# A change to a kernel

A Trainium2 kernel in raw Bass. Each change is traced through the code before it is run; then its result is given, and at the end why.

## The inputs

From the reference program:

~~~python
D_MODEL = 1024
BATCH = 1
SEQ = 512
DEPTH = 2
CTX_LEN = 256
GRID_W = 64
HEAD_DIM = 64
N_HEADS = D_MODEL // HEAD_DIM
CONV_CH = D_MODEL // 2
FOURIER_CH = D_MODEL // 2
FOURIER_GROUP = 64
CONV_WIDTH = 3
WIN_ROWS = 8
WIN_COLS = 16
D_FF = 4 * D_MODEL
N_MOD = 6
EPS = 1e-6
N_META = 16
BLOCK = 128
META_PAD = BLOCK - N_META
ROPE_THETA = 10000.0
NORM_EPS = 1e-6
NEG_INF = -1e30
SWA_HEADS = D_MODEL // (2 * HEAD_DIM)
SWA_KV_HEADS = SWA_HEADS // 4
SWA_GROUP = SWA_HEADS // SWA_KV_HEADS
SWA_WINDOW = 128
SWA_WIDTH = SWA_HEADS * HEAD_DIM
SWA_KV_WIDTH = SWA_KV_HEADS * HEAD_DIM
CONV_CHANNELS = D_MODEL // 2
CONV_WIDTH_2 = 31
CONV_LN_EPS = 1e-5
SB_HEADS = D_MODEL // HEAD_DIM
SB_WIDTH = SB_HEADS * HEAD_DIM
AB_SPLITS = (SWA_WIDTH, SWA_KV_WIDTH, SWA_KV_WIDTH, SWA_WIDTH, 2 * CONV_CHANNELS, CONV_CHANNELS)
AB_IN = sum(AB_SPLITS)
AB_MIX = SWA_WIDTH + CONV_CHANNELS
SB_SPLITS = (SB_WIDTH, SB_WIDTH, SB_WIDTH, SB_WIDTH)
SB_IN = sum(SB_SPLITS)
def setup_inputs(seed=0):
    out = dict(first_inputs(seed))
    for name, value in second_inputs(seed + 1).items():
        if name != "x":
            out[name + "_2"] = value
    return out
def setup_inputs(seed=0):
    import zlib
    import numpy as np
    out = dict(_drawn_inputs(seed))
    spreads = {}
    factors = {'norm_mix_g': 3.977,
     'norm_mlp_g': 17.908,
     'na_q_g': 200.0,
     'na_k_g': 200.0,
     'na_rpb': 200.0,
     'ab_sinks_2': 200.0,
     'ab_conv_ln_b_2': 200.0,
     'meta_tokens_2': 5.068,
     'ab_pre_norm_2': 40.083,
     'ab_conv_b_2': 64.0,
     'ab_conv_ln_g_2': 64.0,
     'ab_post_norm_2': 64.0,
     'sb_pre_norm_2': 56.862,
     'sb_post_norm_2': 64.0,
     'ctx': 6.788,
     'c_ctx': 6.223,
     'na_w_qkv': 5.338,
     'na_w_out': 5.375}
    for name, (base, spread) in spreads.items():
        noise = np.random.default_rng([zlib.crc32(name.encode()), seed]).standard_normal(out[name].shape)
        drawn = base * np.exp(spread * noise) if base else spread * noise
        out[name] = __import__('jax').numpy.asarray(drawn.astype(out[name].dtype))
    for name, factor in factors.items():
        out[name] = (out[name] * factor).astype(out[name].dtype)
    return out
~~~

## The kernel

This version passes the check below. Parts that the changes do not touch are left out, as marked.

~~~python
from contextlib import ExitStack
import numpy as np
import concourse.bass as bass
from concourse import mybir
F32 = mybir.dt.float32
F32R = mybir.dt.float32r
ALU = mybir.AluOpType
ACT = mybir.ActivationFunctionType
AX_X = mybir.AxisListType.X
P = 128
D = 1024
KT_D = D // P
NX = 512
NC = 256
NM = 16
N1 = NX + NC
N2 = NX + NM
HD = 64
# ... lines 19 to 30 left out
SW = 776
# ... lines 32 to 107 left out
TILE = {key: i for i, key in enumerate(TILES)}
# ... lines 109 to 113 left out
def _groups():
# ... lines 115 to 159 left out
        for c in range(1, CHUNKS):
            up(layer, c)
            down(layer, c - 1)
        down(layer, CHUNKS - 1)
    norm(1)
    mlp(0)
    norm(2)
    for i in range(16):
# ... lines 168 to 177 stand in the diff
    mlp(1)
    norm(4)
    for i in range(22):
        g(("in3", i))
        if i == 14:
            g("v3")
        if 9 <= i < 14:
            g(("rot", i - 9))
# ... lines 186 to 200 left out
GROUP = {key: i for i, key in enumerate(GROUPS)}
SIDE_SLOT = ("q", "k0", "k1", "g")
SIDE = [(kind, m) for m in range(KT_D) for kind in (SIDE_SLOT if m + 1 < KT_D else ("g",))]
SIDE_AT = {key: i for i, key in enumerate(SIDE)}
SIDE_BANK = 7
NH = (NX + NM) // 2
# ... lines 207 to 209 left out
SW_AT = {key: i for i, key in enumerate(SW_ITEMS)}
# ... lines 211 to 241 left out
def _con():
    at = 0
    for name, n in (("ident", P), ("mean", P), ("lnmean", P), ("headmean", P), ("rot", P), ("namask", 96),
# ... lines 245 to 254 left out
def build(nc, stream, xT, ctxT, metaT, vecs, consts, d64, ropes, rpb, out):
    with ExitStack() as ctx:
        def sb(name, shape, dt=F32, scope=ctx):
            return scope.enter_context(nc.sbuf_tensor(name, shape, dt))
        def sem(name):
            return ctx.enter_context(nc.semaphore(name))
# ... lines 261 to 266 left out
        S = sb("S", [P, 4 * SW])
# ... lines 268 to 275 left out
        S0, S1, S2, S3 = (S[:, i * SW:(i + 1) * SW] for i in range(4))
# ... lines 277 to 279 left out
        def c_(name):
            at, width = CON[name]
            return con[:, at:at + width]
        with ExitStack() as s:
            HH1 = sb("HH1", [P, KT_D, N1], F32R, s)
            with ExitStack() as s2:
                sb("below_first_rows", [P, 4, N1], F32, s2)
                first_rows = sb("first_rows", [P, 4, 512], F32, s2)
            HL1 = sb("HL1", [P, KT_D, N1], F32R, s)
            with ExitStack() as s2:
                ADA0 = sb("ADA0", [P, ADA_FIRST, TW], F32, s2)
            with ExitStack() as s2:
                sb("below_ring", [P, 4, N1], F32, s2)
                ring0 = sb("ring0", [P, 2, TW], F32, s2)
            GH1 = sb("GH1", [P, KT_D, N1], F32R, s)
            with ExitStack() as s2:
                sb("below_rows", [P, 4, N1], F32, s2)
                ada_acc0 = sb("ada_acc0", [P, 4, 512], F32, s2)
            GL1 = sb("GL1", [P, KT_D, N1], F32R, s)
            with ExitStack() as s2:
                ada_acc1 = sb("ada_acc1", [P, 4, 512], F32, s2)
                ring1 = sb("ring1", [P, 2, TW], F32, s2)
            FT = sb("FT", [P, 4, N1], F32, s)
            sb("beside_ada", [P, ADA_FIRST * TW - 2 * KT_D * N1 - 4 * N1], F32, s)
            D64 = sb("D64", [P, 2 * P], F32, s)
            cond = sb("cond", [P, KT_D, 32], F32, s)
            ada_rows = sb("ada_rows", [P, 512], F32, s)
        with ExitStack() as s:
            with ExitStack() as s2:
                QT1 = sb("QT1", [P, KT_D, NX], F32, s2)
            OH2 = sb("OH2", [P, KT_D, NX], F32R, s)
            with ExitStack() as s2:
# ... lines 312 to 317 stand in the diff
                HL2 = sb("HL2", [P, KT_D, N1], F32R, s2)
            V1s = sb("V1s", [P, 3, D], F32, s)
            QS1 = sb("QS1", [P, 2, 2, NX], F32R, s)
            KS1 = sb("KS1", [P, 2, 2, N1], F32R, s)
            NAP = sb("NAP", [P, 3, 2, 512], F32, s)
            NAPT = sb("NAPT", [P, 2, 2, 512], F32, s)
        with ExitStack() as s:
            HH3 = sb("HH3", [P, KT_D, NX], F32R, s)
# ... lines 326 to 328 left out
        with ExitStack() as s:
# ... lines 330 to 350 left out
        with ExitStack() as s:
            with ExitStack() as s2:
                HH5 = sb("HH5", [P, KT_D, N2], F32R, s2)
                HL5 = sb("HL5", [P, KT_D, N2], F32R, s2)
# ... lines 355 to 367 left out
        def pair(g):
            q, kind = g % 4, GROUPS[g][0]
            flat = ps[:, 2 * q:2 * q + 2, :].rearrange("p b n -> p (b n)")
            half2 = kind in ("in3", "rot", "out3", "k4")
            return flat[:, 512 - N2 // 2:512 + N2 // 2] if half2 else flat
# ... lines 373 to 411 left out
        def sem(name):
            return ctx.enter_context(nc.semaphore(name))
# ... lines 414 to 430 left out
        ps_full = sems("ps_full", 4)
        ps_free = sems("ps_free", 4)
# ... lines 433 to 445 left out
        zpad_set = sem("zpad_set")
        z_done = sem("z_done")
        conv_step = sem("conv_step")
        ay_done = sem("ay_done")
        mix_hi = sem("mix_hi")
        mix_ready = sem("mix_ready")
        u_hi = sem("u_hi")
        hid_hi = sem("hid_hi")
# ... lines 454 to 459 stand in the diff
        qk_hi = sem("qk_hi")
        qk_lo = sem("qk_lo")
        side_full = sem("side_full")
        side_hi = sem("side_hi")
        side_free = sem("side_free")
        v_shift = sem("v_shift")
        bias_in = sems("bias_in", 2)
        bias_done = sem("bias_done")
# ... lines 468 to 518 left out
        def turn(index, q=None, step=0):
            return index // 4 if q is None else index // 4 + (step // 4) * q
        def tile_turn(n, q=None, step=0):
            return turn(n - ADA_ALL, q, step)
# ... lines 523 to 533 left out
        def wait_x(eng, r, j):
# ... lines 535 to 538 left out
            else:
                eng.wait_ge(ps_free[X_GROUP[r](j) % 4], turn(X_GROUP[r](j)) + 1)
# ... lines 541 to 564 left out
        def last_group(n):
# ... lines 566 to 572 left out
            if kind in ("q1", "k1"):
                return GROUP["qk1", i + 8 * (kind == "k1")]
# ... lines 575 to 577 left out
        def _(sp):
# ... lines 579 to 586 left out
            def load_weights(n):
# ... lines 588 to 591 left out
                if n == ADA_IN1:
                    g = GROUP["dft1", 5]
                    sp.wait_ge(ps_full[g % 4], turn(g) + 1)
# ... lines 595 to 635 left out
            for w in range(4):
                for t in range(6):
                    g = GROUP["v1", w, t]
                    sp.wait_ge(ps_free[g % 4], turn(g) + 1)
# ... lines 640 to 655 left out
        def _(pool):
            def split(n):
                slot = n % 4
                pool.wait_ge(hi_done[slot], tile_turn(n) + 1)
                nc.gpsimd.tensor_tensor(WL[:, slot, :], raw[:, slot, :], WH[:, slot, :].bitcast(F32),
                                        ALU.subtract).then_inc(lo_done[slot], 1)
# ... lines 662 to 675 left out
            def rotate(i):
                g = GROUP["rot", i]
                pool.wait_ge(ps_full[g % 4], turn(g) + 1)
# ... lines 679 to 681 left out
                pool.wait_ge(ps_free[g % 4], turn(g) + 1)
# ... lines 683 to 723 left out
        def _(act):
            AHEAD = 3
            def upper(n, q=None, st=0, sg=0):
                slot = n % 4
                act.wait_ge(raw_loaded[slot], 16 * tile_turn(n, q, st) + 16)
                if n >= ADA_ALL + 4:
# ... lines 730 to 737 left out
                    else:
                        g = last_group(n - 4)
                        act.wait_ge(ps_full[g % 4], turn(g, q, sg) + 1)
                nc.scalar.activation(WH[:, slot, :], raw[:, slot, :], ACT.Copy).then_inc(hi_done[slot], 1)
# ... lines 742 to 744 left out
            def full(g, q=None, sg=0):
                act.wait_ge(ps_full[g % 4], turn(g, q, sg) + 1)
            def free(g, q=None, sg=0):
                act.wait_ge(ps_free[g % 4], turn(g, q, sg) + 1)
            act.wait_ge(const_in, 32)
            nc.scalar.activation(sig_c[:], v("cond"), ACT.Sigmoid).then_inc(cond_sig, 1)
            nc.scalar.activation(ROOT[:, 0:1], c_("eps"), ACT.Sqrt)
            def root(g, n):
                full(g)
                for rows, a, b in token_parts(n):
                    ins = nc.scalar.activation(ROOT[0:rows, a:b], pair(g)[0:rows, a:b], ACT.Sqrt, bias=c_("eps")[0:rows])
                ins.then_inc(ps_free[g % 4], 1)
            def square(r, j):
# ... lines 758 to 761 left out
                dst = (S0, S1)[j % 2] if j else S2
                nc.scalar.activation(dst[:, 0:n], XT[:, j, 0:n], ACT.Square).then_inc(sq_done, 1)
            def norm(r, squared=0, after_squares=lambda: None):
# ... lines 765 to 770 left out
                for j in range(KT_D):
                    act.wait_ge(tn_done, KT_D * r + j + 1)
                    t = (S0, S1)[j % 2]
                    if NORM_MOD[r] is None:
                        nc.scalar.activation(hh[:, j, 0:n], t[:, 0:n], ACT.Copy).then_inc(h_hi, 1)
# ... lines 776 to 785 left out
            for i in range(16):
                ahead(TILE["in1", i])
                g = GROUP["in1", i]
                if i < 4:
                    full(g)
                    nc.scalar.activation(FT[:, i, :], pair(g)[:, 0:N1], ACT.Copy).then_inc(ps_free[g % 4], 1)
                elif i % 3 == 1:
                    j = (i - 4) // 3
                    full(g)
# ... lines 795 to 798 left out
                    nc.scalar.activation(S0[:, 0:N1], pair(g)[:, 0:N1], ACT.Copy).then_inc(ps_free[g % 4], 1)
                if i >= 4 and i % 3 == 0:
                    j = (i - 4) // 3
                    act.wait_ge(ay_done, j + 1)
                    nc.scalar.activation(GH1[:, j, :], S3[:, 0:N1], ACT.Copy).then_inc(mix_hi, 1)
            for t in range(6):
                g = GROUP["dft1", t]
                full(g)
                nc.scalar.activation(HH1[:].rearrange("p j n -> p (j n)")[:, t * TW:(t + 1) * TW], pair(g),
                                     ACT.Copy).then_inc(u_hi, 1)
            for i in range(4):
                ahead(TILE["dft", i])
            Y1 = (S0, S1, S2, S3)
            def dft_upper(j):
                act.wait_ge(dft_out, j + 1)
                nc.scalar.activation(GH1[:, 4 + j, :], Y1[j][:, 0:N1], ACT.Copy).then_inc(mix_hi, 1)
            for j in range(4):
                act.wait_ge(dft_x, j + 1)
                nc.scalar.activation(Y1[j][:, NX // 2:NX], pair(GROUP["dft2", j])[:, NX // 2:NX], ACT.Copy).then_inc(dft_even, 1)
            for j in range(4):
                g = GROUP["dft2", j]
                full(g)
                nc.scalar.activation(Y1[j][:, NX + NC // 2:N1], pair(g)[:, NX + NC // 2:N1], ACT.Copy).then_inc(dft_even, 1)
# ... lines 822 to 829 left out
            def mlp_up(layer, c, q):
                n, st, sg = MLP_N[layer], MLP_T[layer], MLP_G[layer]
                for i in range(4):
                    ahead(TILE["up", layer, c, i], q, st, sg)
                    g = GROUP["up", layer, c, i]
                    full(g, q, sg)
# ... lines 836 to 840 left out
                    free(g, q, sg)
# ... lines 842 to 850 left out
            def qk_root(i):
                g, n = GROUP["qksum", i], NX if i < 8 else N1
                if i:
                    act.wait_ge(qk_done, i)
                nc.scalar.activation(S3[:, 0:n], pair(g)[:, 0:n], ACT.Sqrt, bias=c_("eps")).then_inc(ps_free[g % 4], 1)
            for i in range(16):
                n = NX if i < 8 else N1
                ahead(TILE["q1" if i < 8 else "k1", i % 8])
                g = GROUP["qk1", i]
                full(g)
                if i == 0:
                    act.wait_ge(h_ready, 3 * KT_D)
                if i >= 2:
                    act.wait_ge(qk_done, i - 1)
                nc.scalar.activation((S0, S1)[i % 2][:, 0:n], pair(g)[:, 0:n], ACT.Copy).then_inc(raw_copied, 1)
# ... lines 866 to 875 stand in the diff
                    g = GROUP["v1", w, t]
                    full(g)
# ... lines 878 to 883 stand in the diff
                nc.scalar.activation(QS1[:, m % 2, 0, :], QT1[:, m, :], ACT.Copy).then_inc(qk_hi, 1)
            def k_upper(m):
                nc.scalar.activation(KS1[:, m % 2, 0, :], KT1[:, m, :], ACT.Copy).then_inc(qk_hi, 1)
            def na_exps(k):
                act.wait_ge(nmx_done, k + 1)
                if k >= 3:
                    act.wait_ge(pt_full, k - 2)
# ... lines 891 to 893 left out
            def na_pt(k):
# ... lines 895 to 897 left out
                nc.scalar.activation(NAPT[:, k % 2], ps[:, 4:6, :], ACT.Copy).then_inc(pt_done, 1)
            def na_out(m):
                act.wait_ge(o_full, 4 * m + 4)
                nc.scalar.activation(OH2[:, m, :], ps[:, 6 + m % 2, :], ACT.Copy).then_inc(o_hi, 1)
# ... lines 902 to 927 left out
            def ln_root(h):
                act.wait_ge(sw_sfull, SW_AT["ln1", h] + 1)
                nc.scalar.activation(LN_ROOT[:, h * NH:(h + 1) * NH], ps[:, SIDE_BANK, 0:NH], ACT.Sqrt, bias=c_("lneps"))\
# ... lines 931 to 935 left out
            def ln_upper():
                act.wait_ge(ln_c, 4)
                for j in range(4):
                    nc.scalar.activation(CH[:, j, :], CV[:, j, :], ACT.Copy).then_inc(c_hi, 1)
            def pw_upper(m):
                act.wait_ge(sw_sfree, SW_AT["pw", m, 1] + 1)
                nc.scalar.activation(HH4[:, 4 + m, :], SGB[:, m, :], ACT.Copy).then_inc(mix_hi, 1)
            nc.scalar.activation(SWM[:, 0:P], c_("ident"), ACT.Copy).then_inc(mask_r, 1)
            nc.scalar.activation(SWM[:, P:3 * P], c_("swamask"), ACT.Copy).then_inc(mask_r, 1)
            for i in range(22):
                ahead(TILE["in3", i])
                g = GROUP["in3", i]
                if i in (8, 9, 10, 11, 12, 13):
                    full(g)
# ... lines 950 to 953 left out
                    nc.scalar.activation((S0, S1)[i % 2][:, 0:N2], pair(g)[:, 0:N2], ACT.Copy,
                                         scale=HD ** -0.5 if 9 <= i < 13 else 1.0).then_inc(ps_free[g % 4], 1)
                    if i == 12:
                        act.wait_ge(rope_done, 1)
                        nc.scalar.activation(KR[64:128, 1, :], KR[0:64, 0, :], ACT.Copy).then_inc(kr_swapped, 1)
                        nc.scalar.activation(KR[0:64, 1, :], KR[64:128, 0, :], ACT.Copy).then_inc(kr_swapped, 1)
                elif i >= 14:
                    full(g)
                    dst = SGA[:, i - 14, :] if i < 18 else SGB[:, i - 18, :]
                    nc.scalar.activation(dst, pair(g)[:, 0:N2], ACT.Silu).then_inc(ps_free[g % 4], 1)
                elif i % 2 == 0:
                    full(g)
# ... lines 966 to 968 left out
                    if n >= 2:
                        free(GATE_USE[n - 2])
                    nc.scalar.activation((S2, S3)[n % 2][:, 0:N2], pair(g)[:, 0:N2], ACT.Sigmoid).then_inc(ps_free[g % 4], 1)
                if i == 14:
                    g = GROUP["v3"]
                    full(g)
                    nc.scalar.activation(V3[:, 0:4, :].rearrange("p t n -> p (t n)"), pair(g)[:, 0:NX], ACT.Copy)
                    nc.scalar.activation(V3[:, 4, :], pair(g)[:, NX:NX + P], ACT.Identity, scale=c_("meta"))
                    nc.scalar.activation(V3m[:], pair(g)[0:NM, NX + P:NX + 2 * P], ACT.Copy).then_inc(ps_free[g % 4], 1)
# ... lines 978 to 995 left out
            def sw_pt(k):
# ... lines 997 to 1001 left out
                nc.scalar.activation(SW_PT[k % 2][0:q, :, 0:n], ps[0:q, 4:6, 0:n], ACT.Copy).then_inc(sw_ptd, 1)
            def sw_upper(b):
                at = slice(b * P, min(b * P + P, N2))
                act.wait_ge(sw_gated, b + 1)
                nc.scalar.activation(HH4[:, 0:4, at], QR[:, :, at], ACT.Copy).then_inc(sw_ahi, 1)
# ... lines 1007 to 1028 left out
            def post(layer):
# ... lines 1030 to 1033 left out
                for m in range(KT_D):
# ... lines 1035 to 1037 left out
                    nc.scalar.activation(y[:, m, 0:n], pair(g)[:, 0:n], ACT.Copy).then_inc(ps_free[g % 4], 1)
# ... lines 1039 to 1051 left out
            nc.scalar.activation(QS4[:, 0, 0, :], pair(GROUP["q4", 0])[:, 0:NX], ACT.Copy, scale=HD ** -0.5).then_inc(qk_hi, 1)
            full(GROUP["k4", 0])
            nc.scalar.activation(KS4[:, 0, 0, :], pair(GROUP["k4", 0]), ACT.Copy).then_inc(qk_hi, 1)
            for w in range(4):
                ahead(TILE["v4", 2 * w])
                for t in range(5):
                    g = GROUP["v4", w, t]
                    full(g)
                    to, of = V4[:, t, 256 * w:256 * w + 256], pair(g)[:, 0:256]
                    if t < 4:
                        nc.scalar.activation(to, of, ACT.Copy).then_inc(ps_free[g % 4], 1)
                    else:
                        nc.scalar.activation(to, of, ACT.Identity, scale=c_("meta")).then_inc(ps_free[g % 4], 1)
# ... lines 1065 to 1075 left out
            def sb_pt(k):
# ... lines 1077 to 1082 left out
                if b:
                    nc.scalar.activation(pt[:, 0:w + P], ps[:, 4 + e, 0:w + P], ACT.Copy).then_inc(pt_done, 2)
                else:
                    nc.scalar.activation(pt[:, 0:w], ps[:, 4 + e, 0:w], ACT.Copy).then_inc(pt_done, 1)
                    nc.scalar.activation(pt[:, w:w + P], sb_meta(k), ACT.Copy).then_inc(pt_done, 1)
            def sb_out(m):
                act.wait_ge(o_gated, m + 1)
                nc.scalar.activation(OH5[:, m, :], GO4[:], ACT.Copy).then_inc(o_hi, 1)
# ... lines 1091 to 1128 left out
        def _(dve):
            def full(g, q=None, sg=0):
                dve.wait_ge(ps_full[g % 4], turn(g, q, sg) + 1)
            def free(g, q=None, sg=0):
                dve.wait_ge(ps_free[g % 4], turn(g, q, sg) + 1)
# ... lines 1134 to 1141 left out
            def ada_products(n, q=None):
                layer, quad, kk, both, to, step = ada_tile(n)
# ... lines 1144 to 1168 left out
            def ada_cols(layer, b, q=None):
# ... lines 1170 to 1174 left out
                for h in range(2):
# ... lines 1176 to 1178 left out
                    if layer == 0:
                        to, by = (x.rearrange("p (u x e) -> p x u e", u=2, x=4)[:, 2 * h:2 * h + 2] for x in columns(32 + 16 * b, 0, 16))
# ... lines 1181 to 1184 left out
                    to, by = (x.rearrange("p (x e) -> p x e", x=2) for x in columns(8 * b + 4 * h, 8, 4))
                    nc.vector.tensor_tensor(to, sums[:, :, 0:2], by, ALU.add)
                    to, by = (x.rearrange("p (u x e) -> p x u e", u=2, x=4)[:, 2 * h:2 * h + 2, :, 0] for x in columns(32 + 16 * b, 16, 16))
                    nc.vector.tensor_tensor(to, sums[:, :, 2:4], by, ALU.add).then_inc(ps_free[g % 4], 1)
# ... lines 1189 to 1193 left out
            def first_cols(i):
# ... lines 1195 to 1197 left out
                to, bias = (x.rearrange("p (h s c) -> p h s c", h=2, s=2)[:, :, i, :] for x in (mod[0][:, 0:32], vec[:, at:at + 32]))
# ... lines 1199 to 1205 left out
            def norm_sum(r, j):
# ... lines 1207 to 1210 left out
                nc.vector.tensor_tensor(S2[:, 0:n], S2[:, 0:n], (S0, S1)[j % 2][:, 0:n], ALU.add).then_inc(sq_used, 1)
# ... lines 1212 to 1216 left out
            def norm(r):
# ... lines 1218 to 1233 left out
                def lower(j):
# ... lines 1235 to 1246 left out
                    nc.vector.scalar_tensor_tensor(o, i, mod_col(layer, sec, j, 0), h.bitcast(F32), ALU.add,
                                                   ALU.subtract).then_inc(h_ready, 1)
# ... lines 1249 to 1273 left out
            def x_update(g, m, layer, sec, n, q=None, sg=0, order=False):
                full(g, q, sg)
# ... lines 1276 to 1302 left out
            for i in range(16):
                g = GROUP["in1", i]
                j = (i - 4) // 3
                if i >= 4 and i % 3 == 2:
                    full(g)
                    free(GROUP["in1", i - 1])
# ... lines 1309 to 1317 left out
                    nc.vector.tensor_scalar(S2[:, 0:w], S1[:, 2:w + 2], v("conv3", j), None, ALU.mult)\
                      .then_inc(conv_step, 1)
                    for tap in (1, 2):
                        dve.wait_ge(conv_step, 3 * j + tap)
                        nc.vector.scalar_tensor_tensor(S2[:, 0:w], S1[:, 2 - tap:w + 2 - tap], v("conv3", 4 * tap + j),
                                                       S2[:, 0:w], ALU.mult, ALU.add).then_inc(conv_step, 1)
                if i >= 4 and i % 3 == 0:
                    full(g)
# ... lines 1326 to 1328 left out
                    nc.vector.tensor_tensor(S3[:, 0:NX], pair(g)[:, 0:NX], S2[:, 0:NX], ALU.mult)
                    nc.vector.tensor_tensor(S3[:, NX:N1], pair(g)[:, NX:N1], S2[:, NX + 1:N1 + 1], ALU.mult)\
# ... lines 1331 to 1334 left out
                    nc.vector.tensor_tensor(GL1[:, j, :], S3[:, 0:N1], GH1[:, j, :].bitcast(F32), ALU.subtract)\
# ... lines 1336 to 1343 left out
            for t in range(6):
# ... lines 1345 to 1347 left out
                nc.vector.tensor_tensor(HL1[:].rearrange("p j n -> p (j n)")[:, at], pair(g),
                                        HH1[:].rearrange("p j n -> p (j n)")[:, at].bitcast(F32), ALU.subtract)\
# ... lines 1350 to 1353 left out
            def dft_lower(j):
                dve.wait_ge(mix_hi, 4 + j + 1)
                nc.vector.tensor_tensor(GL1[:, 4 + j, :], Y1[j][:, 0:N1], GH1[:, 4 + j, :].bitcast(F32), ALU.subtract)\
                  .then_inc(dft_ready, 1)
                nc.vector.sem_inc(ps_free[GROUP["dft2", j] % 4], 1)
            def sum_and_difference(y, at, n, u):
                lo, hi = slice(at, at + n), slice(at + n, at + 2 * n)
                nc.vector.tensor_tensor(y[:, lo], u[:, lo], y[:, hi], ALU.add)
                return nc.vector.tensor_tensor(y[:, hi], u[:, lo], y[:, hi], ALU.subtract)
            Y1 = (S0, S1, S2, S3)
# ... lines 1364 to 1375 left out
            def mlp_up(layer, c, q):
                n = MLP_N[layer]
                hh, hl = hid(layer, c)
                for i in range(4):
# ... lines 1380 to 1382 left out
                    free(g, q, MLP_G[layer])
                    t, s = (S0, S1)[i % 2][:, 0:n], (S2, S3)[i % 2][:, 0:n]
# ... lines 1385 to 1387 left out
                    nc.vector.tensor_tensor(hl[:, i, 0:n], s, hh[:, i, 0:n].bitcast(F32), ALU.subtract)\
# ... lines 1389 to 1406 left out
            norm(2)
            def qk_norm(i):
                n = NX if i < 8 else N1
                g = GROUP["qksum", i]
                free(g)
                nc.vector.reciprocal(S3[:, 0:n], S3[:, 0:n]).then_inc(qk_rstd, 1)
                dve.wait_ge(qk_rstd, i + 1)
                dve.wait_ge(raw_copied, i + 1)
# ... lines 1415 to 1422 stand in the diff
                nc.vector.tensor_tensor(QS1[:, m % 2, 1, :], QT1[:, m, :], QS1[:, m % 2, 0, :].bitcast(F32), ALU.subtract)
            def k_lower(m):
                dve.wait_ge(qk_hi, 2 * m + 2)
                nc.vector.tensor_tensor(KS1[:, m % 2, 1, :], KT1[:, m, :], KS1[:, m % 2, 0, :].bitcast(F32), ALU.subtract)\
                  .then_inc(qk_lo, 1)
            def na_scores(k):
                m, t = NA_UNITS[k]
                dve.wait_ge(s_full, k + 1)
# ... lines 1431 to 1441 left out
            def na_lower(m):
                dve.wait_ge(o_hi, m + 1)
                nc.vector.tensor_tensor(OL2[:, m, :], ps[:, 6 + m % 2, :], OH2[:, m, :].bitcast(F32), ALU.subtract)\
# ... lines 1445 to 1462 left out
            def conv_tap(n):
# ... lines 1464 to 1466 left out
                if k == 0:
                    free(GATE_USE[j])
# ... lines 1469 to 1474 left out
            def rotate(i):
                g = GROUP["rot", i]
                dst = KR[:, 0, :] if i == 0 else QR[:, i - 1, :]
                full(g)
                dve.wait_ge(rope_in, 16)
                nc.vector.tensor_tensor(dst, pair(g)[:, 0:N2], rope[:, 1, :], ALU.mult).then_inc(ps_free[g % 4], 1)
            def gate(n):
                g = GATE_USE[n]
                full(g)
                free(GATE_G[n])
                nc.vector.tensor_tensor(U3[:, n, 0:N2], pair(g)[:, 0:N2], (S2, S3)[n % 2][:, 0:N2], ALU.mult)\
                  .then_inc(ps_free[g % 4], 1)
            def lower_tile(n):
                slot = n % 4
                dve.wait_ge(hi_done[slot], tile_turn(n) + 1)
                nc.vector.tensor_tensor(WL[:, slot, :], raw[:, slot, :], WH[:, slot, :].bitcast(F32), ALU.subtract)\
# ... lines 1491 to 1494 left out
            def ln_center(h):
                at = slice(h * NH, h * NH + NH)
                dve.wait_ge(sw_sfull, SW_AT["ln0", h] + 1)
                for j in range(4):
                    ins = nc.vector.tensor_tensor(CV[:, j, at], CV[:, j, at], ps[:, SIDE_BANK, 0:NH], ALU.subtract)
# ... lines 1500 to 1509 left out
            def ln_lower():
                for j in range(4):
                    dve.wait_ge(c_hi, j + 1)
                    nc.vector.tensor_tensor(CL[:, j, :], CV[:, j, :], CH[:, j, :].bitcast(F32), ALU.subtract)\
# ... lines 1514 to 1518 left out
            def pw_lower(m):
                dve.wait_ge(mix_hi, 8 + m + 1)
                nc.vector.tensor_tensor(HL4[:, 4 + m, :], SGB[:, m, :], HH4[:, 4 + m, :].bitcast(F32), ALU.subtract)\
# ... lines 1522 to 1529 left out
            def sw_scores(k):
# ... lines 1531 to 1535 left out
                else:
                    every = two[0:NM, :, 0:4 * NM + 4].rearrange("p e (m n) -> p e m n", m=4)
                    s = every[:, :, :, 0:NM]
                    mask = c_("swamask")[0:NM, 0:NM].rearrange("p (a b c) -> p a b c", a=1, b=1).broadcast_to([NM, 2, 4, NM])
# ... lines 1540 to 1553 left out
            def sw_lower(b):
                at = slice(b * P, min(b * P + P, N2))
                dve.wait_ge(sw_ahi, b + 1)
                nc.vector.tensor_tensor(HL4[:, 0:4, at], QR[:, :, at], HH4[:, 0:4, at].bitcast(F32), ALU.subtract)\
# ... lines 1558 to 1587 left out
            def post(layer):
                n, y, gain = ((N2, Y3, "post3"), (NX, Y5, "post4"))[layer]
                for m in range(1, KT_D):
# ... lines 1591 to 1593 left out
                    nc.vector.tensor_tensor(S2[:, 0:n], S2[:, 0:n], (S0, S1)[m % 2][:, 0:n], ALU.add).then_inc(y_sq_used, 1)
# ... lines 1595 to 1617 left out
            nc.vector.scalar_tensor_tensor(QS4[:, 0, 1, :], pair(g)[:, 0:NX], HD ** -0.5, QS4[:, 0, 0, :].bitcast(F32),
                                           ALU.mult, ALU.subtract).then_inc(ps_free[g % 4], 1)
# ... lines 1620 to 1625 left out
            def sb_mask(k):
                dve.wait_ge(s_full, NS + k + 1)
                s = sb_scores(k)[:, 0:P]
                nc.vector.tensor_tensor(s, s, c_("sbmask"), ALU.add).then_inc(s_biased, 1)
# ... lines 1630 to 1696 left out
        def _(pe):
            def weights(n, q=None, st=0):
                pe.wait_ge(lo_done[n % 4], tile_turn(n, q, st) + 1)
            def empty(g, q=None, sg=0):
                if g >= 4:
                    pe.wait_ge(ps_free[g % 4], turn(g, q, sg))
            def parts(slot, h):
                return ((WH[:, slot, :], h[0]), (WH[:, slot, :], h[1]), (WL[:, slot, :], h[0]))
            def column_parts(n):
                if n == N2:
                    return slice(0, N2 // 2), slice(N2 // 2, N2)
                return (slice(0, NX), slice(NX, n)) if n > NX else (slice(0, n),)
            def project(g, tile, h, n, depth=KT_D, width=P, col=0, ready=None, q=None, st=0, sg=0):
# ... lines 1710 to 1719 left out
                ins.then_inc(ps_full[g % 4], 1)
            def project_two(items, h, r, between=lambda k, part: None):
# ... lines 1722 to 1724 left out
                for k in range(KT_D):
                    for x, written, ws in ((h[0], h_hi, (WH, WL)), (h[1], h_ready, (WH,))):
                        between(k, int(x is h[1]))
                        pe.wait_ge(written, KT_D * r + k + 1)
                        for g, tile, n in items:
# ... lines 1730 to 1734 left out
                            if k == KT_D - 1 and x is h[1]:
                                ins.then_inc(ps_full[g % 4], 1)
            def plain(g, lhs, rhs, n):
                empty(g)
                for cols in column_parts(n):
                    ins = nc.tensor.matmul(pair(g)[:, cols], lhs, rhs[:, cols], start=True, stop=True)
                ins.then_inc(ps_full[g % 4], 1)
            def token_rstd(gc, g, n, rstd_ready, count, between=lambda: None):
# ... lines 1743 to 1746 left out
                ins.then_inc(ps_full[gc % 4], 1)
# ... lines 1748 to 1753 left out
                ins.then_inc(ps_full[g % 4], 1)
# ... lines 1755 to 1763 left out
            def ada_first(n):
                g = GROUP["adaf", n // 2]
                if n % 2 == 0:
                    empty(g)
# ... lines 1768 to 1772 left out
            def first_turn(i):
                g = GROUP["adaf", i]
                for n in range(2):
                    pe.wait_ge(ada_copied, 2 * i + n + 1)
                    for x in range(4):
                        at = 2 * (4 * n + x)
                        ins = nc.tensor.matmul(pair(g)[:, at:at + 2], first_rows[:, 2 * i + n, x * P:(x + 1) * P], c_("sel"),
                                               start=True, stop=True)
                ins.then_inc(ps_full[g % 4], 1)
            def ada_sums(layer, b, q=None):
                steps = 32 * (b + 1) + 4 * ADA_0 * layer
                acc = (ada_acc0, ada_acc1)[layer or b == 3]
                for h in range(2):
                    g = GROUP["adas", layer, b, h]
                    empty(g, q, MLP_G[0])
                    pe.wait_ge(acc_step, steps if q is None else steps + 32 * q)
                    for s in range(4):
                        ins = nc.tensor.matmul(pair(g)[32 * s:32 * s + 32, 0:256], c_("first"), acc[:, s, 256 * h:256 * h + 256],
                                               start=True, stop=True)
                    ins.then_inc(ps_full[g % 4], 1)
            def ada_turn(layer, b, q=None):
                for h in range(2):
                    g, rows = GROUP["adat", layer, b, h], GROUP["adas", layer, b, h]
                    empty(g, q, MLP_G[0])
                    pe.wait_ge(ps_free[rows % 4], turn(rows, q, MLP_G[0]) + 1)
                    for x in range(2):
                        ins = nc.tensor.matmul(pair(g)[:, 4 * x:4 * x + 4], ada_rows[:, (2 * h + x) * P:(2 * h + x + 1) * P], c_("sel4"),
                                               start=True, stop=True)
                    ins.then_inc(ps_full[g % 4], 1)
            def values(kind, h, w, n):
# ... lines 1803 to 1807 left out
                for t in range((n + P - 1) // P):
                    g = GROUP[kind, w, t]
                    at = min(t * P, n - P)
                    empty(g)
                    for k in range(KT_D):
                        for i, (x, rhs) in enumerate(((h[0], WH), (h[0], WL), (h[1], WH))):
# ... lines 1814 to 1817 left out
                    ins.then_inc(ps_full[g % 4], 1)
# ... lines 1819 to 1841 left out
            for i in range(4):
                g = GROUP["in1", i]
                pe.wait_ge(ps_free[g % 4], turn(g) + 1)
            for t in range(6):
                g = GROUP["dft1", t]
                empty(g)
# ... lines 1848 to 1851 left out
                ins.then_inc(ps_full[g % 4], 1)
# ... lines 1853 to 1855 left out
            for t in range(6):
                g = GROUP["dft1", t]
                pe.wait_ge(ps_free[g % 4], turn(g) + 1)
            U = [x[:].rearrange("p j n -> p (j n)").rearrange("p (t j a f) -> p t j a f", t=6, j=4, a=2) for x in H1]
            for j in range(4):
                empty(GROUP["dft2", j])
            for i in range(4):
                tile = TILE["dft", i]
                weights(tile)
                for j in range(4):
                    g = GROUP["dft2", j]
                    n, at, halves = (2 * P, 2 * P * i, (2 * (1 - i), 2 * (1 - i) + 1)) if i < 2 else (P, NX + P * (i - 2), (7 - i,))
                    for h, t in enumerate(halves):
                        for a in range(2):
                            for p, (w, u) in enumerate(parts(tile % 4, U)):
# ... lines 1871 to 1875 left out
                    elif i == 3:
                        ins.then_inc(ps_full[g % 4], 1)
# ... lines 1878 to 1903 left out
                    project(GROUP["down", layer, c, m], TILE["down", layer, c, m // 2], hid(layer, c), MLP_N[layer],
                            depth=4, width=256, col=P * (m % 2), ready=hidden if m == 0 else None,
                            q=q, st=MLP_T[layer], sg=MLP_G[layer])
                    if layer == 0 and c % 2 == 0 and m == 1:
                        ada_sums(1, c // 2, q)
                    if layer == 0 and c % 2 == 0 and m == 3:
                        ada_turn(1, c // 2, q)
# ... lines 1911 to 1919 stand in the diff
                elif i > 1:
# ... lines 1921 to 1929 stand in the diff
            QK_PARTS = ((0, 0), (0, 1), (1, 0))
            def na_s(k):
                m, t = NA_UNITS[k]
                if k >= 2:
                    pe.wait_ge(p_done, 2 * (k - 1))
                if t == 0:
                    pe.wait_ge(qk_lo, m + 1)
                at = GRID_R * NA_BASE[t]
                for to, first in ((0, at), (256, NX)):
                    for i, (a, b) in enumerate(QK_PARTS):
                        for e in range(2):
                            rows = slice(64 * e, 64 * e + 64)
                            ins = nc.tensor.matmul(ps[:, 2 * (k % 2) + e, to:to + 256], QS1[rows, m % 2, a, t * P:(t + 1) * P],
                                                   KS1[rows, m % 2, b, first:first + 256], start=(i == 0), stop=(i == 2))
                ins.then_inc(s_full, 1)
            def na_t(k):
# ... lines 1946 to 1948 left out
                for e in range(2):
                    for i in range(4):
                        ins = nc.tensor.transpose(ps[:, 4 + e, i * P:(i + 1) * P], NAP[:, k % 3, e, i * P:(i + 1) * P], c_("ident"))
                ins.then_inc(pt_full, 1)
            def na_pv(k):
# ... lines 1954 to 1959 left out
                for i in range(4):
                    n = (NA_VT[t] + (4, 5))[i]
                    for e in range(2):
                        cols = slice((2 * m + e) * HD, (2 * m + e + 1) * HD)
                        val = V1[:, n, cols] if n < 6 else V1s[:, n - 6, cols]
# ... lines 1965 to 1983 left out
            def sw_item(kind, *at):
                j = SW_AT[(kind, *at)]
                h = at[-1]
                cols = slice(h * NH, h * NH + NH)
# ... lines 1988 to 1995 left out
                for k in range(4):
                    if kind == "pw":
                        first = k * 256 + P * (at[0] % 2)
                        for i, (w, x) in enumerate(parts(TILE["pw", at[0] // 2] % 4, (CH, CL))):
                            ins = nc.tensor.matmul(o, w[:, first:first + P], x[:, k, cols], start=(k == 0 and i == 0), stop=(k == 3 and i == 2))
# ... lines 2001 to 2005 left out
                    ins = nc.tensor.matmul(o, c_("lnmean"), x[:, cols], start=(k == 0), stop=(k == 3))
                ins.then_inc(sw_sfull, 1)
            for i in range(22):
# ... lines 2009 to 2012 left out
                if i == 14:
                    g = GROUP["in3", 13]
                    pe.wait_ge(ps_free[g % 4], turn(g) + 1)
                    g = GROUP["v3"]
                    empty(g)
                    for t in range(5):
                        at = min(t * P, N2 - P)
                        nc.tensor.transpose(pair(g)[:, t * P:(t + 1) * P], S1[:, at:at + P], c_("ident"))
                    nc.tensor.transpose(pair(g)[0:NM, 5 * P:6 * P], S1[:, NX:N2], c_("ident")).then_inc(ps_full[g % 4], 1)
                if 9 <= i < 14:
                    g = GROUP["in3", i - 1]
                    pe.wait_ge(ps_free[g % 4], turn(g) + 1)
                    plain(GROUP["rot", i - 9], c_("rot"), (S0, S1)[(i - 9) % 2], N2)
            def sw_s(k):
# ... lines 2027 to 2029 left out
                if b == 4:
# ... lines 2031 to 2036 left out
                    for e in range(2):
                        sink = ps[0:NM, 2 * (k % 2) + e, 0:4 * NM + 4].rearrange("p (m n) -> p m n", m=4)[:, :, NM]
                        ins = nc.tensor.matmul(sink, c_("ident")[0:NM, 0:NM], v("sinks")[0:NM].rearrange("p (m e) -> p e m", e=2)[:, e],
# ... lines 2040 to 2050 left out
                for e in range(2):
                    ins = nc.tensor.matmul(ps[:, 2 * (k % 2) + e, w + NM:w + NM + 1], c_("ident"), v("sinks", 2 * p + e),
                                           start=True, stop=True)
                ins.then_inc(sw_full, 1)
            def sw_t(k):
# ... lines 2056 to 2059 left out
                if b == 4:
                    for e in range(2):
                        for m in range(4):
                            at = (NM + 1) * m
                            ins = nc.tensor.transpose(ps[0:NM, 4 + e, NM * m:NM * m + NM], SWP[0:NM, k % SW_BUFS, e, at:at + NM],
                                                      c_("ident")[0:NM, 0:NM])
                    ins.then_inc(sw_tf, 1)
                    return
                for e in range(2):
                    for i in range(SW_FULL[b] + 1):
                        at = min(i * P, SW_FULL[b] * P + NM - P)
                        ins = nc.tensor.transpose(ps[:, 4 + e, i * P:(i + 1) * P], SWP[:, k % SW_BUFS, e, at:at + P], c_("ident"))
                ins.then_inc(sw_tf, 1)
            def sw_pv(k):
# ... lines 2074 to 2077 left out
                if b == 4:
                    for m in range(4):
                        for e in range(2):
                            cols = slice((m // 2) * HD, (m // 2 + 1) * HD)
                            ins = nc.tensor.matmul(ps[64 * e:64 * e + 64, 6, m * NM:(m + 1) * NM], V3m[:, cols],
# ... lines 2083 to 2085 left out
                cols = slice((p // 2) * HD, (p // 2 + 1) * HD)
# ... lines 2087 to 2119 left out
            def sb_side(j, blocks):
# ... lines 2121 to 2125 left out
                cols = {"k0": slice(0, NH), "k1": slice(NH, N2)}.get(kind, slice(0, NX))
# ... lines 2127 to 2137 left out
            def sb_s(j):
# ... lines 2139 to 2144 left out
                if j == 0:
                    for part in ("q4", "k4"):
                        pe.wait_ge(ps_free[GROUP[part, 0] % 4], turn(GROUP[part, 0]) + 1)
# ... lines 2148 to 2158 left out
            def sb_t(k):
# ... lines 2160 to 2167 left out
                nc.tensor.transpose(sb_meta(k), a[:, w + NM - P:w + NM], c_("ident")).then_inc(pt_full, 1)
            def sb_pv(j):
# ... lines 2170 to 2173 left out
                for i in range(5 - b):
                    for e in range(2):
                        cols = slice((2 * m + e) * HD, (2 * m + e + 1) * HD)
# ... lines 2177 to 2303 left out
~~~

## The check

Each version is built for the chip and then run in the instruction-level simulator with its race detector on. The run must end, and the outputs must be finite and agree with the reference within bounds. A version can fail by a data race, a semaphore race, a deadlock, NaN or inf, wrong values, a read of memory that it has not written, or a refusal by the build. The simulator fills memory that was never written with NaN and refuses most reads of bytes that still belong to an earlier tile. The race detector takes semaphore waits and drains, with what follows from them, as order. Queue order serves between TensorE's matmuls and transposes, except in the row-tile case below; on another engine it does not order a compute instruction's write after an earlier compute instruction's read, whatever the distance. It also counts as data races, when nothing orders them, two engines on one PSUM bank and 32-partition quadrant, reads included; two matmuls from different row tiles of one tiling mode into one bank and quadrant; and two Pool instructions in which different Q7 cores both read or both write the same 16 partitions, the cores being counted from each operand's start partition. A wait on an engine's compute instruction covers its earlier compute instructions. Most reads of SBUF or PSUM bytes last written under another tensor's name are refused, padding included.

## Change 1, to the kernel above

~~~diff
--- before.py
+++ after.py
@@ -168,10 +168,11 @@
         g(("qk1", i))
         if i:
             g(("qksum", i - 1))
-    g(("qksum", 15))
     for v in range(4):
         for t in range(6):
             g(("v1", v, t))
+        if v == 0:
+            g(("qksum", 15))
     for m in range(KT_D):
         g(("out2", m))
     norm(3)
@@ -312,6 +313,13 @@
                 KT1 = sb("KT1", [P, KT_D, N1], F32, s2)
             OL2 = sb("OL2", [P, KT_D, NX], F32R, s)
             sb("beside_ol", [P, KT_D * (N1 - NX)], F32, s)
+            with ExitStack() as s2:
+                sb("first_v_of_0", [P, 256], F32, s2)
+                SQH = sb("SQH", [P, N1], F32R, s2)
+                sb("first_v_of_1", [P, 256], F32, s2)
+                SQL = sb("SQL", [P, N1], F32R, s2)
+                sb("first_v_of_2", [P, 256], F32, s2)
+                MEAN_R = sb("MEAN_R", [P, P], F32R, s2)
             V1 = sb("V1", [P, 6, D], F32, s)
             with ExitStack() as s2:
                 HH2 = sb("HH2", [P, KT_D, N1], F32R, s2)
@@ -454,6 +462,9 @@
         hid_sq = sem("hid_sq")
         hid_ready = sem("hid_ready")
         raw_copied = sem("raw_copied")
+        mean_r = sem("mean_r")
+        square_hi = sem("square_hi")
+        square_lo = sem("square_lo")
         qk_rstd = sem("qk_rstd")
         qk_done = sem("qk_done")
         qg_done = sem("qg_done")
@@ -866,10 +877,14 @@
                 if i:
                     full(GROUP["qksum", i - 1])
                 nc.scalar.activation(S2[:, 0:n], pair(g)[:, 0:n], ACT.Square).then_inc(ps_free[g % 4], 1)
+                free(g)
+                if i == 0:
+                    nc.scalar.activation(MEAN_R[:], c_("headmean"), ACT.Copy).then_inc(mean_r, 1)
+                else:
+                    nc.scalar.activation(SQH[:, 0:n], S2[:, 0:n], ACT.Copy).then_inc(square_hi, 1)
                 if i:
                     qk_root(i - 1)
             full(GROUP["qksum", 15])
-            qk_root(15)
             for w in range(4):
                 ahead(TILE["v1", 2 * w])
                 for t in range(6):
@@ -878,6 +893,8 @@
                     nc.scalar.activation(V1[:, t, 256 * w:256 * w + 256], pair(g)[:, 0:256], ACT.Copy)\
                       .then_inc(ps_free[g % 4], 1)
                 ahead(TILE["v1", 2 * w + 1])
+                if w == 0:
+                    qk_root(15)
             def q_upper(m):
                 if m >= 2:
                     act.wait_ge(s_full, 4 * (m - 1))
@@ -1415,8 +1432,14 @@
                 dst = (QT1 if i < 8 else KT1)[:, i % 8, 0:n]
                 nc.vector.scalar_tensor_tensor(dst, (S0, S1)[i % 2][:, 0:n], qg8[:] if i < 8 else v("kg"), S3[:, 0:n],
                                                ALU.mult, ALU.mult).then_inc(qk_done, 1)
+            def square_lower(i):
+                n = NX if i < 8 else N1
+                dve.wait_ge(square_hi, i)
+                nc.vector.tensor_tensor(SQL[:, 0:n], S2[:, 0:n], SQH[:, 0:n].bitcast(F32), ALU.subtract).then_inc(square_lo, 1)
             dve.wait_ge(qg_done, 1)
             for i in range(16):
+                if i < 15:
+                    square_lower(i + 1)
                 qk_norm(i)
             def q_lower(m):
                 dve.wait_ge(qk_hi, 2 * m + 1)
@@ -1911,9 +1934,19 @@
             mlp_steps(pe, 0, mlp_up, mlp_down)
             norm(2)
             def qk_sum(i):
-                g = GROUP["qk1", i]
-                pe.wait_ge(ps_free[g % 4], turn(g) + 1)
-                plain(GROUP["qksum", i], c_("headmean"), S2, NX if i < 8 else N1)
+                to = GROUP["qksum", i]
+                if i == 0:
+                    g = GROUP["qk1", 0]
+                    pe.wait_ge(ps_free[g % 4], turn(g) + 1)
+                    plain(to, c_("headmean"), S2, NX)
+                    return
+                empty(to)
+                pe.wait_ge(mean_r, 1)
+                for x, (sq, written) in enumerate(((SQH, square_hi), (SQL, square_lo))):
+                    pe.wait_ge(written, i)
+                    for cols in column_parts(NX if i < 8 else N1):
+                        ins = nc.tensor.matmul(pair(to)[:, cols], MEAN_R[:], sq[:, cols], start=(x == 0), stop=(x == 1))
+                ins.then_inc(ps_full[to % 4], 1)
             for i in range(16):
                 if i == 0:
                     project_two([(GROUP["qk1", j], TILE["q1", j], NX) for j in range(2)], (HH2, HL2), 2)
@@ -1921,9 +1954,10 @@
                     project(GROUP["qk1", i], TILE["q1" if i < 8 else "k1", i % 8], (HH2, HL2), NX if i < 8 else N1)
                 if i:
                     qk_sum(i - 1)
-            qk_sum(15)
             for w in range(4):
                 values("v1", (HH2, HL2), w, N1)
+                if w == 0:
+                    qk_sum(15)
             def all_empty(g):
                 for n in range(g - 4, g):
                     pe.wait_ge(ps_free[n % 4], turn(n) + 1)
~~~

### Trace

1. Inventory.
 - Hunk 1 (`_groups`): `("qksum", 15)` moves from before the v1 groups to after the six groups of `v == 0`. PSUM pair numbers and turns shift.
 - Hunk 2: `SQH`, `SQL` [P, 768] and `MEAN_R` [P, 128], all F32R, are laid over the start of `V1`.
 - Hunk 3: semaphores `mean_r`, `square_hi`, `square_lo`.
 - Hunk 4 (ScalarE): after each square, `free(g)`, then a copy to `MEAN_R` (i = 0) or `SQH`. `qk_root(15)` leaves its place after `full(GROUP["qksum", 15])`.
 - Hunk 5 (ScalarE): `qk_root(15)` runs at the end of v1 trip w = 0.
 - Hunk 6 (VectorE): `square_lower`, called for i + 1 ahead of `qk_norm(i)`.
 - Hunk 7 (TensorE): `qk_sum(i)` for i > 0 becomes two passes over `SQH` and `SQL`.
 - Hunk 8 (TensorE): `qk_sum(15)` moves after `values("v1", ..., 0, N1)`.

2. Overlay, hunk 2. `V1` is 6 x 1024 floats. `first_v_of_0` takes floats 0..255 and `SQH` 256..1023, so `SQH` is row 0, columns 256 up. `first_v_of_1` takes 1024..1279 and `SQL` 1280..2047, row 1 from column 256. `first_v_of_2` takes 2048..2303 and `MEAN_R` 2304..2431, row 2, columns 256..383. The v1 trip w = 0 writes `V1[:, t, 0:256]` only, so it misses all three. Trip w = 1 is the first to write over them. No space is added, since 2432 floats lie below 6144.

3. First trips of the squares. At i = 0 ScalarE writes `S2`, waits `free(g)` for its own increment, then writes `MEAN_R`. TensorE's `qk_sum(0)` waits the same free and reads `S2`[:, 0:512], which is the NX that was written. At i = 1 ScalarE passes `full(GROUP["qksum", 0])` before rewriting `S2`, so TensorE's read has ended. It then writes `SQH` and `square_hi` becomes 1. VectorE's `square_lower(1)` waits `square_hi` 1 and sets `square_lo` to 1, and `qk_sum(1)` waits both at 1 and `mean_r` at 1. Every byte read has a prior writer under the same name.

4. A middle trip, i = 7 to 8. Could `S2`, `SQH` or `SQL` be overwritten while still read? At i = 8 ScalarE first waits `full(GROUP["qksum", 7])`. That increment is on the matmul following the wait `square_lo` >= 7, so VectorE's reads of `S2` and `SQH`, and TensorE's reads of `SQH` and `SQL`, are finished. `square_lower(8)` waits `square_hi` >= 8, which comes after that same full, so `SQL` is safe as well. Width changes to N1 = 768 on all engines at i = 8, by the same test `i < 8`.

5. Does the VectorE order block anything? VectorE runs `square_lower(i + 1)`, then `qk_norm(i)`. The first needs the `SQH` copy of ScalarE trip i + 1; that trip needs `qk_done` >= i for its S0/S1 copy, meaning norms 0..i-1, which precede on VectorE. `qk_norm(i)` needs the free from `qk_root(i)`, issued later in trip i + 1, which itself waits `qk_done` >= i. No cycle. For i = 14 the call is `square_lower(15)` and `square_hi` reaches 15 in trip 15. That closes.

6. Operands. The two-pass matmul takes `MEAN_R` and `SQH`/`SQL`, F32R on both sides, output at most 512 columns per `column_parts`, with `start` on x == 0 and `stop` on x == 1 per column part. The parts of 768 are 0..511 and 512..767. Does the second part's `start` clear the first part's bits? `pair` spans two banks flat, and 512 floats is one bank, so the parts are in different banks; the Trainium skill (PSUM) gives the cleared region as that bank only. `headmean` holds averages over 64 presumably; its values are not printed, and no verdict rests on them.

7. Group numbers around the end. Let qk1 15 be number G. Then qksum 14 is G+1, v1 (0,0) to (0,5) are G+2 to G+7, qksum 15 is G+8, and v1 (1,0) is G+9. The semaphore for a group is number modulo 4, and `turn` is number // 4. TensorE issues in the same order: `values` for w = 0, then `qk_sum(15)`, so the order on TensorE matches the numbers.

8. ScalarE at that point. After trip i = 15 its printed order is: `full(GROUP["qksum", 15])`, then `for w in range(4):`, `ahead(TILE["v1", 2 * w])`, and for each t `full(g)` and the copy to `V1` with `.then_inc(ps_free[g % 4], 1)`. The diff removed `qk_root(15)` but left the `full` line above the loop as context. Question: can that wait be met before any v1 copy?

9. It asks for `ps_full[(G+8) % 4] >= turn(G+8) + 1`. That semaphore gets one increment per group of its residue: G, then G+4 (v1 (0,2)), then G+8. After v1 (0,2) it stands at `turn(G+8)`, one short. Only TensorE's `qk_sum(15)` gives the last increment.

10. TensorE's path to `qk_sum(15)` goes through `values("v1", ..., 0, N1)`, which for N1 = 768 runs t = 0..5, each with `empty(g)`: `ps_free[g % 4] >= turn(g)`. For t = 0 and 1 (G+2, G+3) the required frees are those of G-2 and G-1, squares and roots already issued. For t = 2 (G+4) it needs G freed, by the square of trip 15. For t = 3 (G+5) it needs G+1, qksum 14, freed by `qk_root(14)` in trip 15. For t = 4 (G+6) it needs G+2, v1 (0,0), freed.

11. The free for v1 (0,0) is on ScalarE's `V1` copy at w = 0, t = 0, which stands behind the wait of step 8. So ScalarE waits for qksum 15 full; TensorE waits at v1 (0,4) for v1 (0,0) free; neither can move. Could another engine free it? The only printed release of a v1 group is that copy; SP merely waits on `ps_free` for v1. VectorE is then in `qk_norm(15)`, waiting for the free of qksum 15, so it too stands still. Four pairs cannot hold six v1 groups with no copy between, so no timing avoids it.

12. Hunk 5 in isolation: `qk_root(15)` at the end of w = 0 has no `full` of its own and would lean on the early one. It precedes the w = 1 writes over `SQH`, and that `full` implies TensorE had read `SQH` and `SQL`. Never reached, so nothing else follows from it.

13. Weighing. The `S2`/`SQH`/`SQL` handoffs and the overlay hold on the printed lines, so no race is met earlier there. The cycle of steps 8 to 11 is certain on every schedule: ScalarE is stuck at `full(GROUP["qksum", 15])`, TensorE at `empty` for v1 (0,4). The forecast is a deadlock.

Verdict before the run: it deadlocks (chance of passing: 2 in 100).

### Result

The version deadlocked.

~~~text
DeadlockException: Deadlock detected!
simulate(): machine quiescent with 43 timeline(s) still parked — deadlock:
  core 0 I-11400: parked on SemWait { wait: SyncWait { sync_type: semaphore, id: 133, ant_name: Some("ps_free1"), wait_mode: sem_ge_imm, wait_value: Some(51), wait_reg: None }, receive_overhead_ns: 29 }
  core 0 I-1141
~~~

## Trying a fix

Steps 8 to 11 found this fault. The printed wait, `ps_free1` >= 51, fits TensorE's `empty` at v1 (0,4), though the cut message names no engine. A repair must move ScalarE's `full(GROUP["qksum", 15])` behind the w = 0 copies, directly before `qk_root(15)`.

~~~diff
--- before.py
+++ after.py
@@ -885,5 +885,4 @@
                 if i:
                     qk_root(i - 1)
-            full(GROUP["qksum", 15])
             for w in range(4):
                 ahead(TILE["v1", 2 * w])
@@ -895,4 +894,5 @@
                 ahead(TILE["v1", 2 * w + 1])
                 if w == 0:
+                    full(GROUP["qksum", 15])
                     qk_root(15)
             def q_upper(m):
~~~

The six w = 0 copies now free their pairs before ScalarE waits for qksum 15, so TensorE can reach `qk_sum(15)`. The moved wait still precedes the root and the w = 1 writes over `SQH`, `SQL` and `MEAN_R`, by which time their reads have ended. No count or space changes. What remains is a left-out wait on the later `qk_done`, or a left-out `last_group` line; both are likely sound, so a pass is expected. Chance of passing: 90 in 100.

The patched version passed the check.

The run confirms that the moved `full` ends the deadlock, and it shows no second fault; the patched version was not run on a chip. The patch cures the cycle and gives up no part of the change. The cause's "must" with "directly before" is too strict: a wait anywhere after the copy of v1 (0,2) and before `qk_root(15)` would break the cycle. The forecast guessed at left-out `qk_done` and `last_group` lines.

## Why change 1 failed

A wait may stand in front of an engine's releases only if its producer can run without them. The rule comes from the code's own waits. Before the change qksum 15 preceded v1 (0,0), and its own waits on PSUM pairs asked only for the releases of qk1 14 and qk1 15, both of which ScalarE issues ahead of its wait for qksum 15. On a chip (not run) the waits could not be met either: the Trainium skill's page on hangs lists unsatisfiable semaphore waits as a cause.

The trace in hindsight. The forecast was right, and for the real cause. Steps 8 to 11 decided it, and recounted, their group offsets and turns hold, as do the buffer offsets of step 2.

Step 6 guessed at `headmean` ("presumably") and rested nothing on it. Step 12's remark that `qk_root(15)` "has no `full` of its own" pointed at the place of the repair. The patched version keeps the `S2`, `SQH` and `SQL` handoffs and the `V1` overlay, so its pass settles them as far as the simulator goes. The trace named no second fault, and none showed.

To carry over. When a change moves a producing group later in one engine's order, look at every wait for it, and move each one that now stands before copies that free the PSUM pairs the producer's engine must pass through first. A wait that holds back no such release may stay, as VectorE's in `qk_norm(15)` did.
